# A change to a kernel

A Trainium2 kernel in raw Bass. Each change is traced through the code before it is run; then its result is given, and at the end why.

## The inputs

From the reference program:

~~~python
D_MODEL = 1024
BATCH = 1
SEQ = 256
DEPTH = 2
N_META = 16
D_RNN = D_MODEL
LRU_HEADS = 16
LRU_HEAD_DIM = D_RNN // LRU_HEADS
CONV_A = 4
LRU_C = 8.0
D_CONV = D_MODEL
CONV_B = 3
N_GROUPS = 4
EXPERTS_PER_GROUP = 8
N_EXPERTS = N_GROUPS * EXPERTS_PER_GROUP
TOP_K = 2
D_EXPERT = D_MODEL // 2
BLK = 128
N_MIXERS = 2
N_A_LAYERS = (DEPTH + 1) // 2
N_B_LAYERS = DEPTH // 2
ALPHA = (2.0 * DEPTH) ** 0.25
BETA = (8.0 * DEPTH) ** -0.25
LN_EPS = 1e-5
SSM_GROUP = 16
N_GROUPS_2 = D_MODEL // SSM_GROUP
SSM_STATE = 64
DT_MIN = 1e-3
DT_MAX = 1e-1
N_HEADS = 8
QK_NOPE = 128
QK_ROPE = 64
V_HEAD = 128
Q_LORA = 384
KV_LORA = 256
ROPE_THETA = 10000.0
Q_BLOCK = 128
SM_SCALE = (QK_NOPE + QK_ROPE) ** -0.5
NEG_INF = -1e30
D_FF = 4 * D_MODEL
N_A_LAYERS_2 = DEPTH // 2
N_B_LAYERS_2 = DEPTH - N_A_LAYERS_2
DN_ALPHA = (2 * DEPTH) ** 0.25
DN_BETA = (8 * DEPTH) ** -0.25
RMS_EPS = 1e-6
_drawn_inputs = setup_inputs
def setup_inputs(seed=0):
    out = dict(first_inputs(seed))
    for name, value in second_inputs(seed + 1).items():
        if name != "x":
            out[name + "_2"] = value
    return out
def setup_inputs(seed=0):
    import zlib
    import numpy as np
    out = dict(_drawn_inputs(seed))
    spreads = {}
    factors = {'lru_conv_b': 3.752,
     'lru_b_a': 8.0,
     'lru_b_i': 8.0,
     'moe_b_group': 8.0,
     'moe_b_expert': 7.02,
     'ssm_lam_re_2': 64.0,
     'ssm_lam_im_2': 45.768,
     'ssm_log_dt_2': 46.848,
     'ssm_b_re_2': 63.936,
     'ssm_b_im_2': 64.0,
     'ssm_c_re_2': 64.0,
     'ssm_c_im_2': 64.0,
     'kv_norm_g_2': 8.0,
     'q_norm_g_2': 8.0}
    for name, (base, spread) in spreads.items():
        noise = np.random.default_rng([zlib.crc32(name.encode()), seed]).standard_normal(out[name].shape)
        drawn = base * np.exp(spread * noise) if base else spread * noise
        out[name] = __import__('jax').numpy.asarray(drawn.astype(out[name].dtype))
    for name, factor in factors.items():
        out[name] = (out[name] * factor).astype(out[name].dtype)
    return out
~~~

## The kernel

This version passes the check below. Parts that the changes do not touch are left out, as marked.

~~~python
from contextlib import ExitStack
import math
import numpy as np
import concourse.bass as bass
from concourse import mybir
F32 = mybir.dt.float32
I32 = mybir.dt.int32
U32 = mybir.dt.uint32
ALU = mybir.AluOpType
ACT = mybir.ActivationFunctionType
AX = mybir.AxisListType
P = 128
D = 1024
DC = D // P
NMETA = 16
SEQ = 256
T = NMETA + SEQ
BLOCKS = [(0, NMETA), (NMETA, P), (NMETA + P, P)]
ALPHA = 4.0 ** 0.25
# ... lines 20 to 22 left out
NE = NG * EPG
DE = D // 2
CAP = 32
ROUND_ROWS = NE * CAP
MAX_ROUNDS = -(-T // CAP)
SLOT = 4096
NSLOT = 6
GROUP = 4
NGRP = NE // GROUP
EXTRA = 2
# ... lines 33 to 38 left out
SC_BANKS = ((4, 5, 2), (3, 6, 7))
CONV_A, CONV_B = 4, 3
SG, SC, SS = 64, 16, 64
# ... lines 42 to 55 left out
def first_and_second_block(nc, a, out):
    tab_dram = nc.dram_tensor("s5_tables", [3, P, SLOT], F32).ap()
    ctx = ExitStack()
    with ctx:
        def sb(name, shape, dt=F32):
            return ctx.enter_context(nc.sbuf_tensor(name, shape, dt))
        moe_blocks = [[0, 1, 2], [1, 2]]
# ... lines 63 to 66 left out
        def share(kind, counts):
            total = 0
            for name, n in counts:
                shared[name], base[name] = kind, total
                total += n
        for kind in ("var", "sd", "normed"):
            share(kind, [(f"{n}_{kind}", len(b)) for n, b in ln_blocks.items()])
        for kind in ("turned", "hT"):
            share(kind, [(f"x_{kind}", 6)] + [(f"{n}_{kind}", 2 * len(b)) for n, b in ln_blocks.items()])
        share("mixed", [(f"{n}_mixed", len(b)) for n, b in ln_blocks.items() if n[:3] not in ("ffn", "mlp")])
        share("piece", [(f"{n}_piece", 7 if n.startswith("mlp") else 1) for n in ln_blocks if not n.startswith("ffn")])
        share("products", [(f"mlp{l}_products", 7) for l in range(2)])
        share("sums", [(f"mlp{l}_sums", 8) for l in range(2)])
# ... lines 80 to 90 stand in the diff
        share("masked", [(f"masked{l}", 3 - l) for l in range(2)])
        for kind in ("ff_pair", "ff_copied", "ff_sq"):
            share(kind, [(f"{kind}{l}", NPAIR) for l in range(2)])
        share("ff_weights", [(f"ff_weights{l}", 8) for l in range(2)])
        share("ff_tokens", [(f"ff_tokens{l}", 1) for l in range(2)])
        share("dve_constants", [("par_ready", 1), ("lam", 1), ("soft", 1), ("p_half", 1), ("p_theta", 1), ("s5_coef", 1),
# ... lines 97 to 111 left out
        def S(name):
            name = shared.get(name, name)
            if name not in sems:
                sems[name] = nc.alloc_semaphore(name)
            return sems[name]
        def nth(name, count):
            return S(name), base.get(name, 0) + count
        ring = sb("ring", [P, NSLOT, SLOT])
        work = sb("work", [P, 16384])
        hres = sb("hres", [P, 3, D])
        hT = sb("hT", [P, DC, T])
# ... lines 123 to 125 left out
        ident = sb("ident", [P, P])
        ones = sb("ones", [P, P])
        before = sb("before", [P, P])
# ... lines 129 to 131 left out
        iota_e = sb("iota_e", [P, P])
# ... lines 133 to 142 left out
        slots_left = sb("slots_left", [P, 3, 2])
        meta_h = sb("meta_h", [P, DC, NMETA])
        rounds_i = sb("rounds_i", [1, 2], I32)
        decay = sb("decay", [P, ST])
        phase = sb("phase", [P, 3, ST])
# ... lines 148 to 154 stand in the diff
        weights_u = tmp_a[:, 2 * T:3 * T]
        NTAIL = CONV_B - 1
# ... lines 157 to 159 left out
        flat = tmp_a[0:4, T:2 * T]
        one_hot = rowb[:, 0:3 * P].rearrange("p (b s) -> p b s", b=3)
# ... lines 162 to 211 left out
        place, turn, at = {}, {}, 0
# ... lines 213 to 216 left out
        def place_experts(l):
# ... lines 218 to 224 left out
            for e in range(NE):
                for kind in ("gate", "up", "down"):
# ... lines 227 to 229 left out
                    turned = e if e < EXTRA else e - 1
# ... lines 231 to 250 left out
        def region(start, *shape):
            n = 1
            for x in shape:
                n *= x
            v = work[:, start:start + n]
            if len(shape) == 2:
                return v.rearrange("p (a b) -> p a b", a=shape[0])
            if len(shape) == 3:
                return v.rearrange("p (a b c) -> p a b c", a=shape[0], b=shape[1])
            return v
        pair_bank = ((2, 6), (3, 7), (4, 0), (5, 1))
        def pair_part(j, first, n=1):
            bank, at = next((pair_bank[j % 4][i], row.index(first)) for i, row in enumerate(((2, 6, 1, 3), (4, 5, 7))) if first in row)
# ... lines 264 to 267 left out
        def first_sums(p_):
            at = (2048, 5120)[p_] if p_ < 2 else 8192 + 4096 * (p_ % 2)
# ... lines 270 to 300 left out
        lru_y = region(5400, DC, T)
        lru_r = region(7576, DC, T)
        lru_i = region(9752, DC, T)
        lru_q = region(11928, DC, T)
        soft = sb("soft", [P, 5, DC])
        TC = SEQ + CONV_B - 1
        sc_cg = [region(260 * b, TC) for b in range(2)]
# ... lines 308 to 314 stand in the diff
        pre = work[:, 3348:3348 + 24 * 64].rearrange("p (a b) -> p a b", a=24)
        def pre_row(i, n):
# ... lines 317 to 401 left out
        def _(sp):
# ... lines 403 to 461 left out
            for b, (t0, n) in enumerate(BLOCKS):
                src = a["meta_tokens"] if b == 0 else a["x"][0, t0 - NMETA:t0 - NMETA + n, :]
                sp.dma_start(hres[0:n, b, :], src).then_inc(S(f"x_loaded{b}"), 16)
# ... lines 465 to 492 left out
            for b in (1, 2):
                sp.wait_ge(*nth("mlp1_normed", b))
                t0 = BLOCKS[b][0] - NMETA
                sp.dma_start(out[0, t0:t0 + P, :], hres[:, b, :]).then_inc(S("stored"), 16)
            sp.wait_ge(*nth("stored", 32))
        @block.gpsimd
        def _(pool):
            step = [0]
            def link(ins):
                step[0] += 1
                ins.then_inc(S("pool_step"), 1)
                pool.wait_ge(*nth("pool_step", step[0]))
# ... lines 505 to 587 left out
        def _(pe):
# ... lines 589 to 602 left out
            def project(name, c, bank, t0, n, sem_):
# ... lines 604 to 614 left out
            def rows_out(n, blocks, pieces, left, t_off, ready, between=None):
# ... lines 616 to 633 left out
                for b in blocks:
                    slot_wait(pe, pieces[last - 1])
                    mm = piece(last - 1, b)
                    if b == blocks[-1]:
                        mm.then_inc(S(f"{n}_piece"), 1)
                    if between and b == blocks[0]:
# ... lines 640 to 650 stand in the diff
                return ring[:, g:g + 2, :].rearrange("p u (k n) -> p k u n", k=DC)
            def down(hT_, bank, w):
                w = w.rearrange("p (k n) -> p k n", k=4)
                for k in range(4):
                    for q in range(4):
# ... lines 656 to 678 stand in the diff
                    t0 = BLOCKS[b][0] - (0 if l == 0 else NMETA)
                    for q in range(4):
                        r = slice(32 * q, 32 * q + 32)
                        mm = pe.matmul(ps[:, q, SEQ * (b - 1):SEQ * b], w[r, t0:t0 + P], y[r, :],
                                       start=(first and b == 1), stop=False, skip_group_check=True)
# ... lines 684 to 734 left out
            def moe(l):
                blocks = moe_blocks[l]
                nb = len(blocks)
                def logits(i):
# ... lines 739 to 741 left out
                    for k in range(DC):
                        pe.matmul(out_, hT[:, k, t0:t0 + m], w_route[:, l, k, :], start=(k == 0 and b == 1), stop=False,
                                  skip_group_check=True)
                    return pe.matmul(out_, ones[0:1, 0:m], b_route[0:1, l, :], start=False, stop=(i == nb - 1),
                                     skip_group_check=True)
# ... lines 747 to 765 left out
                for d_ in range(nb):
                    mm = pe.matmul(ps[:, 6, 32 * d_:32 * nb], (before if d_ == 0 else ones)[:, :], o[:, 0:32 * (nb - d_)],
                                   start=(d_ == 0), stop=(d_ == nb - 1), skip_group_check=True)
                mm.then_inc(S(f"ranks{l}"), 1)
                for j in range(nb):
                    mm = pe.matmul(ps[:, 7, P:P + 32], ones[:, :], o[:, 32 * j:32 * j + 32], start=(j == 0), stop=(j == nb - 1),
# ... lines 772 to 782 stand in the diff
                    for i, b in enumerate(blocks):
                        m = BLOCKS[b][1]
                        at = BLOCKS[b][0] - (0 if l == 0 else NMETA)
                        mm = pe.transpose(ps[0:4, 5, at:at + m], choices[0:m, i, :], ident[0:m, 0:m])
                    mm.then_inc(S(f"choices_turned{l}"), 1)
                def spread_choices():
                    nt = T if l == 0 else SEQ
# ... lines 790 to 793 left out
                def keep_rows(b):
                    for q in range(4):
                        pe.matmul(ps[:, q, SEQ * (b - 1):SEQ * b].rearrange("t (p k) -> t k p", k=DC), alphas,
                                  hres[:, b, :].rearrange("t (k p) -> t k p", k=DC)[:, :, 32 * q:32 * q + 32],
                                  start=False, stop=False, skip_group_check=True)
                def weigh_in(e):
                    pe.wait_ge(*nth(f"y_ready{l}", e + 1))
                    pe.wait_ge(*nth(f"weights_in_slots{l}", e + 1))
# ... lines 802 to 809 stand in the diff
                        gu = extra_gu[l].rearrange("p (u k n) -> p k u n", u=2, k=DC)
                    else:
                        for kind in ("gate", "up"):
                            pe.wait_ge(loaded[expert_slots[l, e, kind]], (expert_turn[l, e, kind] + 1) * 16)
# ... lines 814 to 827 stand in the diff
                        rounds = pe.value_load(rounds_i[0:1, l:l + 1], min_val=1, max_val=MAX_ROUNDS)
                    if e >= 1:
                        weigh_in(e - 1)
                    if e in KEEP_AT:
                        keep_rows(KEEP_AT.index(e) + 1)
                    pe.wait_ge(*nth(f"hid_ready{l}", e + 1))
# ... lines 834 to 864 stand in the diff
                weigh_in(NE - 1)
                with pe.If(rounds > 1):
                    pe.wait_ge(*nth(f"y_ready{l}", NE))
                    with pe.Fori(1, rounds) as r:
# ... lines 869 to 878 stand in the diff
                            down(hidT[0], 4, ring[:, 2, :]).then_inc(S(f"more_used{l}"), 1)
# ... lines 880 to 884 left out
            pe.wait_ge(*nth("ident", 1))
# ... lines 886 to 969 left out
            for m in range(1, DC):
                for i, kind in enumerate(("cg", "v", "bg")):
# ... lines 972 to 976 left out
                    bank = SC_BANKS[m % 2][i]
# ... lines 978 to 986 left out
            def s5_inputs(i):
                pe.wait_ge(*nth("ffn1_hT", 2 * i + 2))
                for k in range(CHUNK):
                    for q in range(4):
                        r = slice(32 * q, 32 * q + 32)
                        mm = pe.matmul(ps[:, 4 * i + q, 0:SEQ].rearrange("p (m c) -> p m c", m=DC), pick_ch[r, k, :],
                                       hT[r, :, NMETA + NCH * k + 32 * i:NMETA + NCH * k + 32 * i + 32], start=(k == 0), stop=(k == CHUNK - 1),
                                       skip_group_check=True)
# ... lines 995 to 1024 left out
            def s5_back(h):
# ... lines 1026 to 1028 left out
                bank = 5
# ... lines 1030 to 1058 left out
            for m in range(DC):
                if m >= 2:
                    pe.wait_ge(*nth("glu_done", m - 1))
                for k0, k1 in (((0, 4), (4, DC)) if m == 0 else ((0, DC),)):
                    pe.wait_ge(*nth("s5_g", 1 if k1 == 4 else 2))
# ... lines 1064 to 1171 left out
            for b in range(2):
                for hh in range(2):
                    bank = (7, 0, 1, 6)[2 * b + hh]
# ... lines 1175 to 1178 left out
            for b in range(2):
                bank = (7, 0)[b]
# ... lines 1181 to 1252 left out
        def _(act):
            A = nc.scalar.activation
            step = [0]
            def link(ins):
                step[0] += 1
                ins.then_inc(S("act_step"), 1)
                act.wait_ge(*nth("act_step", step[0]))
            def evac_turned(n, blocks, bank=0, only=None):
                for i, b in enumerate(blocks):
# ... lines 1262 to 1264 left out
                    for h in range(2):
                        j = 2 * i + h
                        act.wait_ge(*nth(f"{n}_turned", j + 1))
                        if n == "ffn1":
                            A(hT[:, 4 * h:4 * h + 4, NMETA:T].rearrange("p m (k c) -> p m k c", k=CHUNK)[:, :, :, 32 * i:32 * i + 32],
                              ps[:, bank + j % 2, :].rearrange("p (m c k) -> p m k c", m=4, k=CHUNK), ACT.Copy).then_inc(S(f"{n}_hT"), 1)
                            continue
                        A(hT[:, 4 * h:4 * h + 4, t0:t0 + m], ps[:, bank + j % 2, :].rearrange("p (c n) -> p c n", c=4)[:, :, 0:m],
                          ACT.Copy).then_inc(S(f"{n}_hT"), 1)
# ... lines 1274 to 1280 left out
            def s5_constants(e):
# ... lines 1282 to 1292 left out
                for n in TURNS_AT.get(e, ()):
                    if 1 <= n <= 4:
                        act.wait_ge(*nth("prep_turned", n + 1))
                        A(b_turned[(n - 1) // 2][:, 8 * ((n - 1) % 2):8 * ((n - 1) % 2) + 8, :],
                          ps[:, 6, :].rearrange("p (c g) -> p c g", c=8), ACT.Copy).then_inc(S("prep_out"), 1)
# ... lines 1298 to 1326 left out
            def moe(l):
                blocks = moe_blocks[l]
                nb = len(blocks)
                nt = T if l == 0 else SEQ
                if l == 0:
                    act.wait_ge(*nth("meta_quads", 1))
                    for hf in range(2):
                        A(meta_quads[:, 512 * hf:512 * hf + 512], ps[:, 2 + hf, :], ACT.Copy).then_inc(S("quads_out"), 1)
                for i in range(nb - 1):
                    deviations(f"mix{l}", only=i)
                for i in range(nb - 1):
                    evac_turned(f"mix{l}", blocks, only=i)
                deviations(f"mix{l}", only=nb - 1)
                evac_turned(f"mix{l}", blocks, only=nb - 1)
                act.wait_ge(*nth(f"glog{l}", 1))
                rt = tmp_a[:, :]
# ... lines 1343 to 1359 stand in the diff
                        act.wait_ge(*nth(f"choices_turned{l}", 1))
                        A(flat[:, 0:nt], ps[0:4, 5, 0:nt], ACT.Copy).then_inc(S(f"choices_flat{l}"), 1)
                    act.wait_ge(*nth(f"hid_turned{l}", e + 1))
                    A(hidT[b], ps[:, 4 + b, 256:256 + P], ACT.Copy).then_inc(S(f"hidT_ready{l}"), 1)
# ... lines 1364 to 1375 stand in the diff
                    if l == 0:
                        s5_constants(e)
# ... lines 1378 to 1380 left out
                with act.If(rounds > 1):
                    with act.Fori(1, rounds) as r:
# ... lines 1383 to 1389 stand in the diff
                            act.wait_ge(*nth(f"more_hid_turned{l}", n + 1))
                            A(hidT[0], ps[:, 4, 256:256 + P], ACT.Copy).then_inc(S(f"more_hidT{l}"), 1)
                act.end_ifs()
                deviations(f"ffn{l}", only=0)
                evac_turned(f"ffn{l}", blocks[-2:], bank=6, only=0)
# ... lines 1395 to 1406 left out
            def lru_gate_act(m):
                act.wait_ge(*nth("lru_gated", m + 1))
                A(lru_r[:, m, :], ps[:, m % 2, 0:T], ACT.Sigmoid, bias=par[:, m, 5:6]).then_inc(S("act_r"), 1)
                A(lru_i[:, m, :], ps[:, 6 + m % 2, 0:T], ACT.Sigmoid, bias=par[:, m, 6:7]).then_inc(S("lru_sig"), 1)
                act.wait_ge(*nth("act_r", m + 1))
                A(lru_r[:, m, :], lru_r[:, m, :], ACT.Tanh, scale=soft[:, 4, m:m + 1]).then_inc(S("lru_tanh"), 1)
            for j in range(DC):
                act.wait_ge(*nth("lru_proj", j + 1))
                A(lru_x[:, j, PAD_A:PAD_A + T], ps[:, 2 + j % 4, 0:T], ACT.Copy).then_inc(S("lru_evac"), 1)
# ... lines 1416 to 1432 left out
            for m in range(DC):
# ... lines 1434 to 1436 left out
                A(sc_cg[m % 2], ps[:, SC_BANKS[m % 2][0], 0:TC], ACT.Copy).then_inc(S("sc_cg_out"), 1)
            moe(1)
            for g in range(DC + 1):
                if g < DC:
                    act.wait_ge(*nth("s5_summed", g + 1))
                    A(s5_yr[:, 4 * g:4 * g + 4, :], ps[:, 2 + g % 3, 0:SEQ].rearrange("p (t c) -> p t c", t=4), ACT.Copy).then_inc(S("s5_y"), 1)
# ... lines 1443 to 1453 left out
            def mlp(layer, before_):
# ... lines 1455 to 1457 left out
                for j in range(NPAIR):
# ... lines 1459 to 1461 left out
                    A(ff_p1[j % 4], pair_part(j, 1), ACT.Copy).then_inc(S(f"ff_copied{layer}"), 1)
# ... lines 1463 to 1471 left out
            for b in range(2):
                for i, (bank, n, full, dst) in enumerate(((2, KVL, KVL + ROPE, ckv), (4, QL, QL, cq))):
                    act.wait_ge(*nth("latent", 2 * b + i + 1))
                    A(dst[:, b, :], ps[:, bank + b, 0:full], ACT.Copy).then_inc(S("latent_out"), 1)
# ... lines 1476 to 1482 left out
            A(ckvT, ps[:, 0, :].rearrange("p (k n) -> p k n", k=2), ACT.Copy).then_inc(S("ckvT"), 1)
            for j in range(4):
                act.wait_ge(*nth("keys", j + 1))
                A(knT[:, 2 * j:2 * j + 2, :], ps[:, 2 + j, :].rearrange("p (h n) -> p h n", h=2), ACT.Copy).then_inc(S("keys_out"), 1)
            act.wait_ge(*nth("cq_turned", 1))
            A(cqT[:, 0:2, :], ps[:, 1, :].rearrange("p (k n) -> p k n", k=2), ACT.Copy).then_inc(S("cqT_a"), 1)
            A(cqT[:, 2, :], ps[:, 6, 0:256], ACT.Copy).then_inc(S("cqT_a"), 1)
            act.wait_ge(*nth("cqT_a", 2))
            act.sem_inc(S("cqT"), 1)
            def qr_evac():
# ... lines 1493 to 1497 left out
                A(krT, ps[:, 7, 0:SEQ], ACT.Copy).then_inc(S("queries_out"), 1)
            for j in range(4):
# ... lines 1500 to 1502 left out
                A(qnT[:, 2 * j:2 * j + 2, :], ps[:, 2 + j, :].rearrange("p (h n) -> p h n", h=2), ACT.Copy).then_inc(S("queries_out"), 1)
            act.wait_ge(*nth("queries_out", 7))
            act.sem_inc(S("attn_left"), 1)
            for u in range(2 * HEADS + 3):
# ... lines 1507 to 1511 left out
                if u >= 3:
                    v = u - 3
                    act.wait_ge(*nth("prob_turned", v + 1))
                    A(probT[v % 2][:, 0:v % 2 + 1, :], ps[:, 4 + v % 2, 0:P * (v % 2 + 1)].rearrange("p (c n) -> p c n", n=P),
                      ACT.Copy).then_inc(S("probT"), 1)
# ... lines 1517 to 1519 left out
        def _(dve):
            V = nc.vector
            step = [0]
            def link(ins):
                step[0] += 1
                ins.then_inc(S("dve_step"), 1)
                dve.wait_ge(*nth("dve_step", step[0]))
# ... lines 1527 to 1549 left out
            def mix_norm(n, write=plain):
                blocks = ln_blocks[n]
                for i, b in enumerate(blocks):
                    m = BLOCKS[b][1]
                    dve.wait_ge(*nth(f"{n}_mixed", i + 1))
                    link(V.scalar_tensor_tensor(out=tmps[i % 2][0:m, :], in0=hres[0:m, b, :], scalar=ALPHA,
                                                in1=ps[0:m, 2 + 2 * b:4 + 2 * b, :].rearrange("p a n -> p (a n)"),
# ... lines 1557 to 1573 stand in the diff
                if e >= 1:
                    dve.wait_ge(*nth(f"weights_in_slots{l}", e))
                if e >= 2:
                    dve.wait_ge(*nth(f"combined{l}", e - 1))
                V.scalar_tensor_tensor(out=w, in0=spread[:, 0, 0:nt], scalar=at, in1=spread[:, 2, 0:nt], op0=ALU.is_equal, op1=ALU.mult)
                link(V.scalar_tensor_tensor(out=u, in0=spread[:, 1, 0:nt], scalar=at, in1=spread[:, 3, 0:nt],
                                            op0=ALU.is_equal, op1=ALU.mult))
                ins = V.tensor_tensor(w, w, u, ALU.add)
                if l == 0:
                    link(ins)
                    ins = V.tensor_tensor(meta_w[e % 2], w[:, 0:NMETA].unsqueeze(1).to_broadcast([P, 4, NMETA]),
                                          quarter[:, 0:4].unsqueeze(2).to_broadcast([P, 4, NMETA]), ALU.mult)
                ins.then_inc(S(f"weights_in_slots{l}"), 1)
            def route(l):
# ... lines 1588 to 1603 left out
                picked, cmp8 = both_of(rb, 384, NE), rb[:, 576:576 + 16 * nb].rearrange("p (b w) -> p b w", w=MAX_ROUNDS - 1)
# ... lines 1605 to 1642 left out
                rank = ps[:, 6, 0:32 * nb].rearrange("p (b e) -> p b e", b=nb).unsqueeze(1).to_broadcast([P, 2, nb, NE])
                link(V.tensor_tensor(picked, o12, rank, ALU.mult))
                link(V.tensor_reduce(rk, picked.rearrange("p k b e -> p (k b) e"), AX.X, ALU.add))
                link(V.tensor_tensor(cmp8, wide(rk, MAX_ROUNDS - 1, 2 * nb),
                                     marks[:, :].unsqueeze(1).to_broadcast([P, 2 * nb, MAX_ROUNDS - 1]), ALU.is_ge))
                link(V.tensor_reduce(p2, cmp8, AX.X, ALU.add))
# ... lines 1649 to 1655 stand in the diff
                link(V.reciprocal(gsum, gsum))
                dve.wait_ge(*nth(f"vexp{l}", 1))
# ... lines 1658 to 1773 left out
            def s5_constants(e):
# ... lines 1775 to 1778 left out
                for n in TURNS_AT.get(e, ()):
# ... lines 1780 to 1789 left out
                    elif n in (10, 11):
                        dve.wait_ge(*nth("prep_turned", n + 1))
                        for h in range(2):
                            r = slice(64 * h, 64 * h + 64)
                            ins = V.tensor_copy(tab_t[r, 16 * (n - 10):16 * (n - 10) + 16, 3 * SC:4 * SC],
                                                ps[r, 6, :].rearrange("p (t e c) -> p t e c", t=16, e=2)[:, :, h, :])
                        ins.then_inc(S("prep_out"), 1)
# ... lines 1797 to 1805 left out
                if e == 16:
# ... lines 1807 to 1809 left out
                    V.tensor_copy(spread_ch.rearrange("p (e k c) -> p e k c", e=2, k=4),
                                  same_ch.rearrange("p (e c) -> p e c", e=2).unsqueeze(2).to_broadcast([P, 2, 4, SC])).then_inc(S("s5_same"), 1)
                if e == 17:
                    link(V.memset(shifted, 0.0))
                    for k in range(1, 4):
                        ins = V.tensor_copy(shifted[:, k - 1, :].rearrange("p (e n) -> p e n", e=2)[:, :, 0:64 - SC * k],
                                            ident[:, :].rearrange("p (e n) -> p e n", e=2)[:, :, SC * k:64])
                    ins.then_inc(S("s5_shift"), 1)
# ... lines 1818 to 1822 left out
            def rotations(e):
# ... lines 1824 to 1843 left out
                if e == 13:
# ... lines 1845 to 1848 left out
                    for q in (2, 3):
                        link(V.tensor_tensor(fold_ch, fold_ch, ident[:, 32 * q:32 * q + 32], ALU.add))
                    for k in range(CHUNK):
                        ins = V.tensor_copy(eight[:, k, :, k, :], fold_ch.rearrange("p (e c) -> p e c", e=2))
                    ins.then_inc(S("sel_ready"), 1)
            def moe(l):
                blocks = moe_blocks[l]
# ... lines 1856 to 1867 stand in the diff
                        dve.wait_ge(*nth(f"spread_out{l}", 1))
                        dve.wait_ge(*nth(f"rounds_known{l}", 1))
# ... lines 1870 to 1872 left out
                    if e == 1:
                        link(V.tensor_scalar(alphas, ident[:, :], ALPHA, None, ALU.mult))
                    if l == 0 and e == 0:
                        V.tensor_copy(two(meta_rows, DC), unpacked(hres[0:NMETA, 0, :])).then_inc(S("meta_rows"), 1)
# ... lines 1877 to 1881 left out
                with dve.If(rounds > 1):
                    nb, nt = len(blocks), T if l == 0 else SEQ
                    w, u, at = weights_t[0][:, 0:nt], weights_u[:, 0:nt], slot_ids[:, NE:NE + 1]
                    dve.wait_ge(*nth(f"combined{l}", NE))
                    V.tensor_scalar(slots_left[:, 0:nb, :], slots_left[:, 0:nb, :], float(-P), None, ALU.add)
                    V.tensor_scalar(at, slot_ids[:, 0:1], float(ROUND_ROWS), None, ALU.add).then_inc(S(f"more_at{l}"), 1)
                    with dve.Fori(1, rounds) as r:
                        with dve.Fori(0, NE) as e:
                            n = (r - 1) * NE + e
                            dve.wait_ge(*nth(f"more_at{l}", n + 1))
                            for i in range(nb):
                                ins = V.tensor_scalar(one_hot[:, i, 0:CAP], iota_e[:, 0:CAP], slots_left[:, i, 0:1], None, ALU.is_equal)
                            ins.then_inc(S(f"more_firsts{l}"), 1)
                            dve.wait_ge(*nth(f"more_firsts{l}", n + 1))
                            for i in range(nb):
                                ins = V.scalar_tensor_tensor(out=one_hot[:, i, 0:CAP], in0=iota_e[:, 0:CAP], scalar=slots_left[:, i, 1:2],
                                                             in1=one_hot[:, i, 0:CAP], op0=ALU.is_equal, op1=ALU.add)
                            ins.then_inc(S(f"more_slots{l}"), 1)
                            V.scalar_tensor_tensor(out=w, in0=spread[:, 0, 0:nt], scalar=at, in1=spread[:, 2, 0:nt],
                                                   op0=ALU.is_equal, op1=ALU.mult)
                            V.scalar_tensor_tensor(out=u, in0=spread[:, 1, 0:nt], scalar=at, in1=spread[:, 3, 0:nt],
                                                   op0=ALU.is_equal, op1=ALU.mult).then_inc(S(f"more_halves{l}"), 1)
# ... lines 1904 to 1914 left out
                            V.tensor_scalar(at, at, float(CAP), None, ALU.add).then_inc(S(f"more_at{l}"), 1)
# ... lines 1916 to 1918 left out
                if l == 0:
                    V_x = meta_x.rearrange("p (q h) t -> p h q t", h=2)
                    tail = slice(NMETA - NTAIL, NMETA)
                    for h in range(2):
                        ins = V.scalar_tensor_tensor(out=V_x[:, h], in0=meta_h[:, :, :].rearrange("p (q h) t -> p h q t", h=2)[:, h, :, tail],
# ... lines 1924 to 1962 left out
            for q in range(4):
                r = slice(32 * q, 32 * q + 32)
                ins = V.tensor_scalar(ident[r, 32 * q:32 * q + 32], across[r, :], down_[r, 0:1], None, ALU.is_equal)
            ins.then_inc(S("ident"), 1)
# ... lines 1967 to 2014 left out
            for m in range(DC):
                dve.wait_ge(*nth("lru_evac", m + 1))
                link(V.tensor_scalar(lru_c[:, m, :], lru_x[:, m, 0:T], par[:, m, 0:1], par[:, m, 4:5], ALU.mult, ALU.add))
                for k in range(1, CONV_A):
                    ins = V.scalar_tensor_tensor(out=lru_c[:, m, :], in0=lru_x[:, m, k:k + T], scalar=par[:, m, k:k + 1],
# ... lines 2020 to 2022 left out
                ins.then_inc(S("lru_conv"), 1)
# ... lines 2024 to 2028 left out
            V.tensor_scalar(quad_sum, iota_e[:, 0:NMETA], slot_ids[:, NE:NE + 1], None, ALU.is_equal).then_inc(S("quad_sum"), 1)
# ... lines 2030 to 2109 left out
            def mlp_norm(layer):
# ... lines 2111 to 2115 left out
                for x, b in ((x1, 1), (x2, 2)):
                    ins = V.scalar_tensor_tensor(out=x, in0=hres[:, b, :].rearrange("p (h n) -> p h n", h=2), scalar=ALPHA,
# ... lines 2118 to 2284 left out
~~~

## The check

Each version is built for the chip and then run in the instruction-level simulator with its race detector on. The run must end, and the outputs must be finite and agree with the reference within bounds. A version can fail by a data race, a semaphore race, a deadlock, NaN or inf, wrong values, a read of memory that it has not written, or a refusal by the build. The simulator fills memory that was never written with NaN and refuses most reads of bytes that still belong to an earlier tile.

## Change 1, to the kernel above

~~~diff
--- before.py
+++ after.py
@@ -80,11 +80,11 @@
         for kind in ("gate_up", "silu", "hid_ready", "hid_turned", "hidT_ready", "down", "y_ready", "weights_in_slots",
                      "combined"):
             share(kind, [(f"{kind}{l}", NE) for l in range(2)])
-        share("slots_of_tokens", [(f"slots_of_tokens{l}", NGRP) for l in range(2)])
-        share("dispatched", [(f"dispatched{l}", 2 * NGRP) for l in range(2)])
-        share("rows_picked", [(f"rows_picked{l}", 2 * NGRP) for l in range(2)])
-        share("rows_out", [(f"rows_out{l}", 2 * NGRP) for l in range(2)])
-        share("xT_ready", [(f"xT_ready{l}", 2 * NGRP) for l in range(2)])
+        share("one_hots", [(f"one_hots{l}", NGRP + 1) for l in range(2)])
+        share("dispatched", [(f"dispatched{l}", NE) for l in range(2)])
+        share("rows_picked", [(f"rows_picked{l}", NE) for l in range(2)])
+        share("rows_out", [(f"rows_out{l}", NE) for l in range(2)])
+        share("xT_ready", [(f"xT_ready{l}", NE + 1) for l in range(2)])
         for kind in ("logits", "choice", "ranks", "totals", "glog", "gexp", "vdiff", "vexp", "choices_ready",
                      "choices_turned", "choices_flat", "choices_spread", "spread_out", "rounds_known"):
             share(kind, [(f"{kind}{l}", 1) for l in range(2)])
@@ -148,7 +148,7 @@
         int_p = sb("int_p", [P, 2], I32)
         ps = ctx.enter_context(nc.psum_tensor("ps", [P, 8, 512], F32))
         alphas = hT[:, 0, 0:P]
-        picked_rows = [hT.rearrange("p k t -> p (k t)")[:, T * j:T * j + 4 * P] for j in (1, 3)]
+        picked_rows = [hT.rearrange("p k t -> p (k t)")[:, T * j:T * j + 2 * P] for j in (1, 2)]
         tmps = [tmp_a[:, :], multi[:, 2048:3072]]
         gain_bc, bias_bc = multi[:, 0:1024], multi[:, 1024:2048]
         weights_t = [tmp_a[:, T * b:T * b + T] for b in range(2)]
@@ -308,7 +308,7 @@
         sc_cv = [region(520 + 260 * b, TC) for b in range(2)]
         sc_a = region(1040, SEQ)
         sc_z = region(1300, DC, SEQ)
-        xT = [region(1024 * b, DC, P) for b in range(2)]
+        xT = [region(DC * CAP * b, 2, DC // 2, CAP) for b in range(2)]
         meta_rows = region(1024, 1024)[0:NMETA]
         spread = region(2048, 4, T)
         picks = region(3136, 4, P)[0:4]
@@ -640,11 +640,11 @@
                         between()
                     slot_wait(pe, pieces[last])
                     piece(last, b).then_inc(S(f"{n}_mixed"), 1)
-            def gate_up(x, bank, gu, k0=0, k1=DC):
-                for k in range(k0, k1):
+            def gate_up(x, bank, gu, chunks=range(DC)):
+                for k in chunks:
                     for q in range(4):
                         mm = pe.matmul(ps[32 * q:32 * q + 32, bank, 0:256].rearrange("p (u n) -> p u n", u=2),
-                                       x[:, k, :], gu[:, k, :, 2 * P * (q // 2):2 * P * (q // 2) + 2 * P].rearrange("p u (n r) -> p u r n", r=2)[:, :, q % 2, :],
+                                       x[:, k % 2, k // 2, :], gu[:, k, :, 2 * P * (q // 2):2 * P * (q // 2) + 2 * P].rearrange("p u (n r) -> p u r n", r=2)[:, :, q % 2, :],
                                        start=(k == 0), stop=(k == DC - 1))
                 return mm
             def pair(g):
@@ -656,23 +656,26 @@
                         mm = pe.matmul(ps[32 * q:32 * q + 32, bank, 0:256], hT_[:, 32 * k:32 * k + 32],
                                        w[:, k, 256 * q:256 * q + 256], start=(k == 0), stop=(k == 3))
                 return mm
-            def dispatch(blocks, k0, n, bank, width):
-                for k in range(k0, k0 + n):
+            def dispatch(blocks, bank):
+                for k in range(DC):
+                    at = CAP * (DC // 2 * (k % 2) + k // 2)
                     for i, b in enumerate(blocks):
                         m = BLOCKS[b][1]
-                        mm = pe.matmul(ps[:, bank, width * (k - k0):width * (k - k0) + width], hres[0:m, b, P * k:P * k + P],
-                                       one_hot[0:m, i, 0:width], start=(i == 0), stop=(i == len(blocks) - 1), skip_group_check=True)
+                        mm = pe.matmul(ps[:, bank, at:at + CAP], hres[0:m, b, P * k:P * k + P],
+                                       one_hot[0:m, i, 0:CAP], start=(i == 0), stop=(i == len(blocks) - 1), skip_group_check=True)
                 return mm
-            def pick_rows(l, blocks, h, bank):
+            def pick_rows(l, blocks, e):
                 for i, b in enumerate(blocks):
                     m = BLOCKS[b][1]
-                    mm = pe.matmul(ps[:, bank, :], one_hot[0:m, i, 0:P], hres[0:m, b, 4 * P * h:4 * P * h + 4 * P],
-                                   start=(i == 0), stop=(i == len(blocks) - 1))
+                    for q in range(4):
+                        mm = pe.matmul(ps[32 * q:32 * q + 32, 6, 0:2 * P], one_hot[0:m, i, CAP * (e % GROUP):CAP * (e % GROUP) + CAP],
+                                       hres[0:m, b, 2 * P * q:2 * P * q + 2 * P], start=(i == 0), stop=(i == len(blocks) - 1),
+                                       skip_group_check=True)
                 mm.then_inc(S(f"rows_picked{l}"), 1)
-            def turn_rows(l, n, bank):
-                pe.wait_ge(*nth(f"rows_out{l}", n + 1))
-                for c in range(4):
-                    mm = pe.transpose(ps[:, bank, P * c:P * c + P], picked_rows[n % 2][:, P * c:P * c + P], ident[:, :])
+            def turn_rows(l, e):
+                pe.wait_ge(*nth(f"rows_out{l}", e + 1))
+                for c in range(2):
+                    mm = pe.transpose(ps[:, 6, P * (c + 2):P * (c + 2) + P], picked_rows[e % 2][:, P * c:P * c + P], ident[:, :])
                 mm.then_inc(S(f"dispatched{l}"), 1)
             def combine(l, w, y, wm, first):
                 for b in (1, 2):
@@ -772,11 +775,9 @@
                                    skip_group_check=True)
                 mm.then_inc(S(f"totals{l}"), 1)
                 keep_busy(5)
-                pe.wait_ge(*nth(f"slots_of_tokens{l}", 1))
-                for h in range(2):
-                    pick_rows(l, blocks, h, 6 - h)
-                for h in range(2):
-                    turn_rows(l, h, 6 - h)
+                pe.wait_ge(*nth(f"one_hots{l}", 1))
+                pick_rows(l, blocks, 0)
+                turn_rows(l, 0)
                 def turn_choices():
                     pe.wait_ge(*nth(f"choices_ready{l}", 1))
                     pe.wait_ge(*nth(f"xT_ready{l}", 2))
@@ -802,8 +803,8 @@
                     combine(l, weights_t[e % 2], y_out[e % 2], meta_w[e % 2], e == 0).then_inc(S(f"combined{l}"), 1)
                 preps = 0
                 for e in range(NE):
-                    b, g, j = e % 2, e // GROUP, e % GROUP
-                    pe.wait_ge(*nth(f"xT_ready{l}", 2 * g + (1 if e == 0 else 2)))
+                    b = e % 2
+                    pe.wait_ge(*nth(f"xT_ready{l}", 1 if e == 0 else e + 2))
                     gate_, down_ = expert_slots[l, e, "gate"], expert_slots[l, e, "down"]
                     if gate_ is None:
                         pe.wait_ge(*nth(f"extra_gu{l}", 32))
@@ -814,14 +815,13 @@
                         gu = pair(gate_)
                     if e >= 2:
                         pe.wait_ge(*nth(f"y_ready{l}", e - 1))
-                    x = xT[g % 2][:, :, 32 * j:32 * j + 32]
                     if e == 0:
-                        gate_up(x, 4 + b, gu, 0, 4)
+                        gate_up(xT[0], 4, gu, range(0, DC, 2))
                         pe.wait_ge(*nth(f"xT_ready{l}", 2))
-                        gate_up(x, 4 + b, gu, 4, DC).then_inc(S(f"gate_up{l}"), 1)
+                        gate_up(xT[0], 4, gu, range(1, DC, 2)).then_inc(S(f"gate_up{l}"), 1)
                         turn_choices()
                     else:
-                        gate_up(x, 4 + b, gu).then_inc(S(f"gate_up{l}"), 1)
+                        gate_up(xT[b], 4 + b, gu).then_inc(S(f"gate_up{l}"), 1)
                     if e == 1:
                         pe.wait_ge(*nth(f"spread_out{l}", 1))
                         pe.wait_ge(*nth(f"rounds_known{l}", 1))
@@ -834,31 +834,31 @@
                     pe.transpose(ps[:, 4 + b, 256:256 + P], hid[b], ident[:, :]).then_inc(S(f"hid_turned{l}"), 1)
                     if e == 0:
                         spread_choices()
-                    if j >= 2 and g + 1 < NGRP:
-                        h = j - 2
-                        pe.wait_ge(*nth(f"slots_of_tokens{l}", g + 2))
-                        pe.wait_ge(*nth(f"xT_ready{l}", 2 * g + 2 + h))
-                        if l == 0:
+                    if e + 1 < NE:
+                        pe.wait_ge(*nth(f"one_hots{l}", (e + 1) // GROUP + 2))
+                        if l == 0 and e >= 1:
                             pe.wait_ge(*nth("meta_out", 1))
                             if preps:
                                 pe.wait_ge(*nth("prep_out", preps))
-                        pick_rows(l, blocks, h, 6)
+                        pick_rows(l, blocks, e + 1)
                     pe.wait_ge(*nth(f"hidT_ready{l}", e + 1))
                     if down_ is None:
                         pe.wait_ge(*nth("extra_down", 16 * (l + 1)))
                     else:
                         pe.wait_ge(loaded[down_], (expert_turn[l, e, "down"] + 1) * 16)
                     down(hidT[b], 4 + b, extra_down[l] if down_ is None else ring[:, down_, :]).then_inc(S(f"down{l}"), 1)
-                    if j >= 2 and g + 1 < NGRP:
-                        turn_rows(l, 2 * g + 2 + h, 6)
+                    if e + 1 < NE:
+                        pe.wait_ge(*nth(f"xT_ready{l}", e + 2))
+                        turn_rows(l, e + 1)
                     if l == 0 and e == 0:
                         pe.wait_ge(*nth("meta_rows", 1))
+                        pe.wait_ge(*nth("xT_ready0", 3))
                         for c in range(DC):
                             mm = pe.transpose(ps[:, 6, NMETA * c:NMETA * c + NMETA], meta_rows[:, P * c:P * c + P], ident[0:NMETA, 0:NMETA])
                         mm.then_inc(S("meta_turned"), 1)
                     if l == 0 and e in TURNS_AT:
-                        if j >= 2 and g + 1 < NGRP:
-                            pe.wait_ge(*nth("xT_ready0", 2 * g + 1 + j))
+                        if e + 1 < NE:
+                            pe.wait_ge(*nth("xT_ready0", e + 3))
                         for n in TURNS_AT[e]:
                             s5_turns(n)
                             preps += 1
@@ -869,10 +869,10 @@
                         with pe.Fori(0, NE) as e:
                             n = (r - 1) * NE + e
                             pe.wait_ge(*nth(f"more_slots{l}", n + 1))
-                            dispatch(blocks, 0, DC, 6, CAP).then_inc(S(f"more_dispatched{l}"), 1)
+                            dispatch(blocks, 6).then_inc(S(f"more_dispatched{l}"), 1)
                             pe.wait_ge(*nth(f"more_xT{l}", n + 1))
                             pe.wait_ge(*nth(f"more_loaded{l}", (n + 1) * 48))
-                            gate_up(xT[0][:, :, 0:CAP], 4, pair(0)).then_inc(S(f"more_gate_up{l}"), 1)
+                            gate_up(xT[0], 4, pair(0)).then_inc(S(f"more_gate_up{l}"), 1)
                             pe.wait_ge(*nth(f"more_hid{l}", n + 1))
                             pe.transpose(ps[:, 4, 256:256 + P], hid[0], ident[:, :]).then_inc(S(f"more_hid_turned{l}"), 1)
                             pe.wait_ge(*nth(f"more_hidT{l}", n + 1))
@@ -1343,17 +1343,16 @@
                 A(rt[:, 16:16 + 4 * nb], rt[:, 0:4 * nb], ACT.Exp).then_inc(S(f"gexp{l}"), 1)
                 act.wait_ge(*nth(f"vdiff{l}", 1))
                 A(rt[:, 36:36 + nb], rt[:, 32:32 + nb], ACT.Exp).then_inc(S(f"vexp{l}"), 1)
-                def rows_kept(n, bank):
-                    act.wait_ge(*nth(f"rows_picked{l}", n + 1))
-                    A(picked_rows[n % 2], ps[:, bank, :], ACT.Copy).then_inc(S(f"rows_out{l}"), 1)
-                for h in range(2):
-                    rows_kept(h, 6 - h)
-                for h in range(2):
-                    act.wait_ge(*nth(f"dispatched{l}", h + 1))
-                    A(xT[0][:, 4 * h:4 * h + 4, :], ps[:, 6 - h, :].rearrange("p (k s) -> p k s", k=4), ACT.Copy)\
-                        .then_inc(S(f"xT_ready{l}"), 1)
+                def rows_kept(e):
+                    act.wait_ge(*nth(f"rows_picked{l}", e + 1))
+                    A(picked_rows[e % 2], ps[:, 6, 0:2 * P], ACT.Copy).then_inc(S(f"rows_out{l}"), 1)
+                turned = ps[:, 6, 2 * P:4 * P].rearrange("p (c q s) -> p c q s", c=2, s=CAP)
+                rows_kept(0)
+                act.wait_ge(*nth(f"dispatched{l}", 1))
+                for c in range(2):
+                    A(xT[0][:, c], turned[:, c], ACT.Copy).then_inc(S(f"xT_ready{l}"), 1)
                 for e in range(NE):
-                    b, g, j = e % 2, e // GROUP, e % GROUP
+                    b = e % 2
                     act.wait_ge(*nth(f"gate_up{l}", e + 1))
                     A(silu[b], ps[:, 4 + b, 0:P], ACT.Silu).then_inc(S(f"silu{l}"), 1)
                     if e == 0:
@@ -1364,12 +1363,10 @@
                     if e == 0:
                         act.wait_ge(*nth(f"choices_spread{l}", 1))
                         A(spread[:, :, 0:nt], ps[:, 0:4, 0:nt], ACT.Copy).then_inc(S(f"spread_out{l}"), 1)
-                    if j >= 2 and g + 1 < NGRP:
-                        h = j - 2
-                        rows_kept(2 * g + 2 + h, 6)
-                        act.wait_ge(*nth(f"dispatched{l}", 2 * g + 3 + h))
-                        A(xT[(g + 1) % 2][:, 4 * h:4 * h + 4, :], ps[:, 6, :].rearrange("p (k s) -> p k s", k=4), ACT.Copy)\
-                            .then_inc(S(f"xT_ready{l}"), 1)
+                    if e + 1 < NE:
+                        rows_kept(e + 1)
+                        act.wait_ge(*nth(f"dispatched{l}", e + 2))
+                        A(xT[(e + 1) % 2], turned, ACT.Copy).then_inc(S(f"xT_ready{l}"), 1)
                     if l == 0 and e == 0:
                         act.wait_ge(*nth("meta_turned", 1))
                         A(meta_h[:, :, :], ps[:, 6, 0:DC * NMETA].rearrange("p (c t) -> p c t", c=DC), ACT.Copy).then_inc(S("meta_out"), 1)
@@ -1383,7 +1380,7 @@
                         with act.Fori(0, NE) as e:
                             n = (r - 1) * NE + e
                             act.wait_ge(*nth(f"more_dispatched{l}", n + 1))
-                            A(xT[0][:, :, 0:CAP], ps[:, 6, 0:DC * CAP].rearrange("p (k s) -> p k s", k=DC), ACT.Copy)\
+                            A(xT[0], ps[:, 6, 0:DC * CAP].rearrange("p (c q s) -> p c q s", c=2, s=CAP), ACT.Copy)\
                                 .then_inc(S(f"more_xT{l}"), 1)
                             act.wait_ge(*nth(f"more_gate_up{l}", n + 1))
                             A(silu[0], ps[:, 4, 0:P], ACT.Silu).then_inc(S(f"more_silu{l}"), 1)
@@ -1557,17 +1554,20 @@
                                                 op0=ALU.mult, op1=ALU.add))
                     statistics(n, i, b)
                     normalised(n, i, b, write)
-            def one_hots(l, down_by, width):
+            def one_hots(l, slots):
                 nb = len(moe_blocks[l])
-                if down_by:
-                    link(V.tensor_scalar(slots_left[:, 0:nb, :], slots_left[:, 0:nb, :], float(-down_by), None, ALU.add))
                 for i in range(nb):
-                    ins = V.tensor_scalar(one_hot[:, i, 0:width], iota_e[:, 0:width], slots_left[:, i, 0:1], None, ALU.is_equal)
+                    ins = V.tensor_scalar(one_hot[:, i, slots], iota_e[:, slots], slots_left[:, i, 0:1], None, ALU.is_equal)
                 link(ins)
                 for i in range(nb):
-                    ins = V.scalar_tensor_tensor(out=one_hot[:, i, 0:width], in0=iota_e[:, 0:width], scalar=slots_left[:, i, 1:2],
-                                                 in1=one_hot[:, i, 0:width], op0=ALU.is_equal, op1=ALU.add)
-                return ins
+                    ins = V.scalar_tensor_tensor(out=one_hot[:, i, slots], in0=iota_e[:, slots], scalar=slots_left[:, i, 1:2],
+                                                 in1=one_hot[:, i, slots], op0=ALU.is_equal, op1=ALU.add)
+                ins.then_inc(S(f"one_hots{l}"), 1)
+            def next_one_hots(l, g):
+                nb = len(moe_blocks[l])
+                dve.wait_ge(*nth(f"rows_picked{l}", GROUP * g))
+                link(V.tensor_scalar(slots_left[:, 0:nb, :], slots_left[:, 0:nb, :], float(-P), None, ALU.add))
+                one_hots(l, slice(0, P))
             def slot_weights(l, e):
                 nt = T if l == 0 else SEQ
                 w, u, at = weights_t[e % 2][:, 0:nt], weights_u[:, 0:nt], slot_ids[:, e:e + 1]
@@ -1649,7 +1649,11 @@
                 link(V.scalar_tensor_tensor(out=rk, in0=p2, scalar=float(ROUND_ROWS - CAP), in1=rk, op0=ALU.mult, op1=ALU.add))
                 link(V.tensor_tensor(slots_left[:, 0:nb, :].rearrange("p b k -> p k b"), rk.rearrange("p (k b) -> p k b", k=2),
                                      ix.rearrange("p (k b) -> p k b", k=2), ALU.add))
-                one_hots(l, 0, P).then_inc(S(f"slots_of_tokens{l}"), 1)
+                link(V.tensor_tensor(picked, iota_e[:, 0:CAP].unsqueeze(1).unsqueeze(1).to_broadcast([P, 2, nb, CAP]),
+                                     slots_left[:, 0:nb, :].rearrange("p b k -> p k b").unsqueeze(3).to_broadcast([P, 2, nb, CAP]),
+                                     ALU.is_equal))
+                V.tensor_tensor(one_hot[:, 0:nb, 0:CAP], picked[:, 0], picked[:, 1], ALU.add).then_inc(S(f"one_hots{l}"), 1)
+                one_hots(l, slice(CAP, P))
                 V.tensor_copy(choices[:, 0:nb, 0:2], slots_left[:, 0:nb, :])
                 dve.wait_ge(*nth(f"gexp{l}", 1))
                 link(V.tensor_reduce(gsum, gexp, AX.X, ALU.add))
@@ -1856,12 +1860,11 @@
                 mix_norm(f"mix{l}", to_packed)
                 route(l)
                 for e in range(NE):
-                    b, g, j = e % 2, e // GROUP, e % GROUP
+                    b = e % 2
                     if e >= 1:
                         slot_weights(l, e)
-                    if j == 1 and g + 1 < NGRP:
-                        dve.wait_ge(*nth(f"dispatched{l}", 2 * g + 2))
-                        one_hots(l, P, P).then_inc(S(f"slots_of_tokens{l}"), 1)
+                    if e % GROUP == GROUP - 1 and e + 1 < NE:
+                        next_one_hots(l, (e + 1) // GROUP)
                     dve.wait_ge(*nth(f"silu{l}", e + 1))
                     V.tensor_tensor(hid[b], silu[b], ps[:, 4 + b, P:2 * P], ALU.mult).then_inc(S(f"hid_ready{l}"), 1)
                     if e == 0:
~~~

### Trace

1. Hunks in order.
 - Semaphore shares: `slots_of_tokens` becomes `one_hots` (NGRP+1); `dispatched`, `rows_picked` and `rows_out` get NE; `xT_ready` gets NE+1.
 - `picked_rows`: two 256-column views of `hT` at T and 2T.
 - `xT`: 2 x [2, 4, 32] at work 0 and 256.
 - PE helpers: `gate_up` indexes `x[:, k % 2, k // 2, :]`; `dispatch`, `pick_rows` and `turn_rows` work per expert in bank 6.
 - PE `moe`: prologue, e==0 split, pick and turn each expert, new waits before meta and s5 turns, the more-loop.
 - ACT: `rows_kept(e)`, the `turned` view, copies to `xT`.
 - DVE: `one_hots(l, slots)`, `next_one_hots`, first one-hots through `picked`, and the call at e%4==3.

2. Semaphore totals. NE=32, GROUP=4, NGRP=8. `one_hots`: route increments twice, `next_one_hots` runs for e=3,7,...,27, seven times; 9 = NGRP+1. `xT_ready`: two half copies for expert 0 and 31 more, 33 = NE+1. `rows_picked`, `rows_out` and `dispatched`: one prologue plus 31, 32 each. The layer-1 bases 9, 33 and 32 match.

3. Is the feature layout consistent? `pick_rows` puts `hres` columns 256q to 256q+255 of slot s on partition 32q+s, columns 0:256. Transposing column block c gives, on partition p, column (q,s), `hres` column 256q+128c+p. That is chunk k=2q+c. The view `"p (c q s) -> p c q s"` over columns 256:512 lands it at `xT[:, c, q, s]`, and `gate_up` reads `[k % 2, k // 2]`, the same place. `dispatch` writes at 32*(4*(k%2)+k//2), the same order. For e=0 the c=0 copy covers k=0,2,4,6, which is the first `range(0, DC, 2)`; start is at k==0 and stop at k==7. This agrees.

4. Slot selection. Expert e uses one-hot columns 32*(e%4). After g subtractions of 128 the group's slots lie in 0..127. Seven subtractions happen in the loop, and the more-loop's own `-P` makes 1024 = ROUND_ROWS, as needed. The expert-0 one-hot is an equality over [P,2,nb,32] followed by an add of two halves; CAP equals NE=32, so `picked`'s shape fits. `picked`'s last reader, the `tensor_reduce` into `rk`, is linked before the overwrite. The 4-D broadcast has the same rank as the existing `rank` operand, and all operands are in SBUF from partition 0.

5. Can DVE write `one_hot` columns 32:128 while PE reads 0:32 for expert 0? The bytes are disjoint. The add that makes 0:32 carries increment 1; the last STT carries increment 2. PE waits for 1 for expert 0 and (e+1)//4+2 later: e+1=1 gives 2, e+1=4 gives 3, e+1=31 gives 9. Overwriting for group g waits `rows_picked` 4g; at g=1 that is experts 0 to 3, all readers. The subtraction is linked, and so is the first pass before the second. The intra-DVE dependencies close.

6. Does that DVE wait deadlock? At DVE e=3 it needs pick(3), issued in PE iteration 2 after `hid_ready` 3, which DVE gave at e=2. The pick also follows `weigh_in(1)`, which needs weights 2, from DVE e=1. PE iteration 3 then gets `hid_ready` 4 after `next_one_hots`, and picks 4. At the last, DVE e=27 waits 28, and pick(27) is in PE iteration 26. No cycle.

7. Bank 6 ownership, per expert. Pick(e+1) overwrites 0:256: its old content left with `rows_out` e+1. ACT may still read 256:512, a bank collision, unless expert e's copy is over: the top of iteration e waits `xT_ready` e+2, and e=0 waits 2 before its second half. ACT then reads only after `rows_picked`, the transposes wait `rows_out`, and ACT waits `dispatched`. For pick(0), DVE's `rank` read of bank 6 precedes `one_hots` 1 by linked instructions. The start flags: each q clears only its own quadrant, as the Trainium skill on PSUM states for `first_mm` (bank x quadrants written), and bank 6 holds no other open group here. M=32 at partitions 32q is a column tile of the kind `gate_up` already uses.

8. Meta and s5 turns in bank 6. At e=0 pick(1) and turn(1) come before the meta transposes, which wait `xT_ready0` 3, expert 1's copy. Pick(2) waits `meta_out` 1. Turns at e wait `xT_ready0` e+3; at e=31 the top wait of 33 has closed the last copy. Each later pick waits `prep_out` for all turns so far. Does that wait cycle? The visible evacuations belong to `s5_constants(e)` of the same e, and ACT reaches that after copying expert e+1, without needing a later PE step. On DVE, `s5_constants` belongs to the same expert, and PE waits for a later expert's `hid_ready` anyway. Some evacuation lines are left out; nothing printed contradicts this.

9. ACT against PE at e=0. ACT order: silu, choices flat, hidT, spread, `rows_kept(1)`, dispatched 2, copy, meta. PE order: gate_up, turn choices, hid turn, spread choices, pick(1), down, turn(1), meta. Each wait refers to an earlier partner action, so it progresses. Bank 5 no longer holds turned rows; choices still use it after `choices_ready`.

10. Buffer reuse. `picked_rows[e%2]` at hT 272:528 and 544:800: rewritten for e+2 after ACT waited `dispatched` e+2, so the transposes of e are over. `alphas` occupies 0:128, apart from both. First writes follow `rows_picked` 1, after the PE logits that read `hT`. `xT[(e+1)%2]` is written after ACT waited `gate_up` e+1, and its old reader was gate_up(e-1). Work columns 0:512 lie inside the former xT[0], so no tenant is met earlier; `meta_rows` at 1024:2048 no longer shares with `xT`.

11. More-loop. `xT[0]` is read whole with the same c,q,s order, and ACT's copy follows `more_dispatched`, so writer and reader match. `one_hot` is rewritten only after `combined` NE, past all picks.

12. Weighing. The riskiest new access is pick(e+1) into bank 6 next to ACT's read of the turned half; the `xT_ready` e+2 wait closes it. The first-group split of `one_hot` is closed by disjoint columns and two increments. No fault is found in the printed lines; hidden evacuations of the s5 turns leave some doubt. The forecast is that the version passes.

Verdict before the run: it passes the check (chance of passing: 87 in 100).

### Result

The version passed the check. It also gave the right result on a Trainium2 chip.

## Why change 1 passed

A near version failed with a data race:

~~~text
PsumBankConflict: PSUM bank conflict (core 0): PE WRITE(ps) and the earlier Activation READ(ps) both use PSUM bank 6, partitions 0-31, and nothing orders them: the earlier instruction is Activation instruction #71 and engine PE is only synchronized with Activation instructions through #70.
Prior Instruction I-9934 : ACT Activation wait:S[dispatched]>=2 out=[dt.float32@work_set+256:[[16384, 128], [1, 256]]] in=[dt.float32@ps_set+3328:[[4096, 128], [1, 256]], 0, 1, 0] func=ActivationFunctionType.Copy  update:S[xT_ready]++1
[cut]
~~~

From that version to this one:

~~~diff
--- before.py
+++ after.py
@@ -853,4 +853,5 @@
                     if l == 0 and e == 0:
                         pe.wait_ge(*nth("meta_rows", 1))
+                        pe.wait_ge(*nth("xT_ready0", 3))
                         for c in range(DC):
                             mm = pe.transpose(ps[:, 6, NMETA * c:NMETA * c + NMETA], meta_rows[:, P * c:P * c + P], ident[0:NMETA, 0:NMETA])
~~~

The tightest place is bank 6 at layer 0, e == 0. The PE queue runs `turn_rows(l, 1)` and then the meta transposes into `ps[:, 6, NMETA * c:NMETA * c + NMETA]`, columns 0 to 127. ACT meanwhile copies `turned`, columns 256 to 511, into `xT[1]`. The columns are disjoint but the bank and partitions are the same. The line `pe.wait_ge(*nth("xT_ready0", 3))` holds PE back: two half copies for expert 0 make 2, and the copy for expert 1 makes 3.

The near version lacks only that line. Its message names a PE write against the ACT copy that waits `S[dispatched]>=2`, reads `ps_set+3328` (6 × 512 + 256), writes `work_set+256` and updates `xT_ready`: that is expert 1's copy. PE was synchronized only through #70, likely the `rows_kept(1)` copy, which `turn_rows` awaits through `rows_out`. The PE instruction is not printed; it is likely the first meta transpose. `meta_rows` comes from DVE and does not order that ACT read.

The rule is in the message and in the Trainium skill on PSUM: two engines may not touch one bank and quadrant unordered, even at different columns. The near version on a chip: not run.

The trace in hindsight. Step 8 decided it: it says the meta transposes "wait `xT_ready0` 3, expert 1's copy", which is the line whose absence produced the near version's conflict. Step 7 closes the same hazard for the next pick with `xT_ready` e+2; step 12 ranks that pick as riskiest, while the near run shows the meta transposes to be an equally exposed neighbour.

Step 8 also rested on left-out evacuation lines for the s5 turns, and step 4 on the unprinted helper behind `picked`. The pass settles both doubts for the simulated input; the chip run gave the right result too. The more-loop of step 11 may not have been entered, so the result need not test it.

To carry over. When per-expert work moves into a PSUM bank that other steps borrow, check that each borrowing PE write waits for the last ACT read of that bank, even where their columns are disjoint.
